# A change to a kernel

A Trainium2 kernel in Tile for eight cores. Each change is traced through the code before it is run; then its result is given, and at the end why.

## The inputs

From the reference program:

~~~python
D_MODEL = 1024
BATCH = 1
SEQ = 1024
DEPTH = 1
DEC_BATCH = 1
DEC_SEQ = 1024
PAST_LEN = 128
GRID_W = 64
GLA_HEADS = 4
GLA_DK = 64
GLA_DV = 128
GLA_KEY = GLA_HEADS * GLA_DK
GLA_VAL = GLA_HEADS * GLA_DV
GLA_RANK = 16
GLA_TAU = 16.0
GLA_CHUNK = 64
POOL_GROUPS = 4
POOL_GC = 64
POOL_WIDTH = POOL_GROUPS * POOL_GC
POOL_WINDOWS = (2, 4, 8, 16)
NA_HEADS = 4
NA_HD = 64
NA_WIDTH = NA_HEADS * NA_HD
NA_WIN_R = 8
NA_WIN_C = 16
N_BRANCH = 3
D_FF = -(-8 * D_MODEL // (3 * 256)) * 256
DEEPNORM_ALPHA = (2 * DEPTH) ** 0.25
DEEPNORM_BETA = (8 * DEPTH) ** -0.25
LN_EPS = 1e-5
RMS_EPS = 1e-6
IN_SIZES = (GLA_KEY, GLA_KEY, GLA_VAL, GLA_VAL, 2 * GLA_RANK, POOL_WIDTH, 3 * NA_WIDTH, N_BRANCH * D_MODEL)
D_IN = sum(IN_SIZES)
IN_OFFSETS = [int(v) for v in np.cumsum(IN_SIZES)[:-1]]
kernel_name = 'hybrid_gla_pool_natten_encoder'
_first_inputs = setup_float32
_narrow_inputs = setup_float32
~~~

The reference program's inputs, by name, type and shape, before any split over the cores:

~~~text
x_prompt: bfloat16 [1, 1024, 1024]
x_sample: bfloat16 [1, 1024, 1024]
w_in: bfloat16 [1, 1024, 5664]
gla_up_f: bfloat16 [1, 16, 256]
gla_up_b: bfloat16 [1, 16, 256]
gla_bias_f: bfloat16 [1, 256]
gla_bias_b: bfloat16 [1, 256]
gla_norm: bfloat16 [1, 128]
pool_w: bfloat16 [1, 4, 64, 64]
pool_scale: bfloat16 [1, 256]
na_rpb: bfloat16 [1, 4, 15, 31]
w_br_a: bfloat16 [1, 512, 1024]
w_br_b: bfloat16 [1, 256, 1024]
w_br_c: bfloat16 [1, 256, 1024]
w_out: bfloat16 [1, 1024, 1024]
ln1_g: bfloat16 [1, 1024]
ln1_b: bfloat16 [1, 1024]
w_gate: bfloat16 [1, 1024, 2816]
w_up: bfloat16 [1, 1024, 2816]
w_down: bfloat16 [1, 2816, 1024]
ln2_g: bfloat16 [1, 1024]
ln2_b: bfloat16 [1, 1024]
~~~

## The kernel

This version passes the check below. Parts that the changes do not touch are left out, as marked.

~~~python
import numpy as np
import ml_dtypes
import concourse.bass as bass
import concourse.tile as tile
from concourse import mybir
from concourse.libnrt import PhysicalAddress
from concourse.replica_groups import get_dma_mask_from_physical, logical_to_physical_core_id
BF = mybir.dt.bfloat16
F32 = mybir.dt.float32
U8 = mybir.dt.uint8
AF = mybir.ActivationFunctionType
OP = mybir.AluOpType
ALPHA = 2.0 ** 0.25
NEG = -1.0e30
KB = 1024
GROUPS = [list(range(8))]
def input_shard_spec():
    return {}
def _consts():
    ident = np.eye(128, dtype=np.float32)
    m = np.arange(128)[:, None]
    l = np.arange(128)[None, :]
    same = (m // 64) == (l // 64)
# ... lines 24 to 26 left out
    for gi, w in enumerate((2, 4, 8, 16)):
        full = np.zeros((1024, 1024), np.float32)
        for t in range(1024):
            lo = max(t - w // 2, 0)
            hi = min(t + w - w // 2, 1024)
            full[lo:hi, t] = 1.0 / (hi - lo)
            full[t, t] -= 1.0
# ... lines 34 to 41 left out
    for p in range(128):
        rq, cq = p // 16, p % 16
        for gt, g in enumerate((0, 1, 3)):
            c = 16 * g + cq
            c0 = min(max(c - 8, 0), 48)
            for ck in range(32):
                ca = starts[g] + ck
                if c0 <= ca < c0 + 16:
                    colm[p, gt, ck] = 0.0
        for half in range(2):
            r = rq + 8 * half
            r0 = min(max(r - 4, 0), 8)
            for rk in range(12):
                ra = rk + 4 * half
                if r0 <= ra < r0 + 8:
                    rowm[p, half, rk] = 0.0
    bf = lambda a: np.ascontiguousarray(a).astype(ml_dtypes.bfloat16)
    return bf(ident), maskf, maskb, bf(band.reshape(4, 128, 640)), bf(colm.reshape(128, 96)), bf(rowm.reshape(128, 24))
def kernel(tc, ins, outs):
    nc = tc.nc
    pe, act, dve, pool_e, sp = nc.tensor, nc.scalar, nc.vector, nc.gpsimd, nc.sync
    pid = nc.partition_id()
    seq = pid // 4
    hd = pid % 4
    c_ident, c_mf, c_mb, c_band, c_col, c_row = _consts()
    d_ident = nc.inline_tensor(c_ident, name="c_ident")
# ... lines 68 to 71 left out
    d_row = nc.inline_tensor(c_row, name="c_row")
    w_in = ins["w_in"]
    with tc.manual_schedule(engines={mybir.EngineType.SP, mybir.EngineType.PE}), tc.sbuf_pool(name="big", bufs=1) as sb, tc.psum_pool(name="ps", bufs=1) as ps, \
            tc.tile_pool(name="dr", bufs=1, space=bass.MemoryType.DRAM) as dr:
        def T(name, shape, dt, off):
            return sb.tile(shape, dt, name=name, offset=off)
        def PM(name):
            return ps.tile([128, 512], F32, name=name, tag="m", bufs=3)
        def PS(name):
            return ps.tile([128, 512], F32, name=name, tag="s", bufs=2)
        def PG(name):
            return ps.tile([128, 512], F32, name=name, tag="g", bufs=3)
        def PMB(name):
            return ps.tile([128, 1024], BF, name=name, tag="m", bufs=3)
        def PSB(name):
            return ps.tile([128, 1024], BF, name=name, tag="s", bufs=2)
        cur = [0]
        def A(name, shape, dt):
            n = int(np.prod(shape[1:])) * (4 if dt == F32 else 2 if dt == BF else 1)
            n = (n + 31) // 32 * 32
            t = T(name, shape, dt, cur[0])
            cur[0] += n
            return t
        ident = A("ident", [128, 128], BF)
        ones = A("ones", [128, 128], BF)
        maskf = A("maskf", [128, 128], U8)
        maskb = A("maskb", [128, 128], U8)
        band = A("band", [128, 640], BF)
        upw = A("upw", [128, 128], BF)
        gnormb = A("gnormb", [128, 1], BF)
        gnorm = A("gnorm", [128, 1], F32)
        pscb = A("pscb", [128, 1], BF)
        psc = A("psc", [128, 1], F32)
        poolw = A("poolw", [128, 128], BF)
        epsr = A("epsr", [128, 1], F32)
        mhalf = A("mhalf", [128, 1], F32)
        cmb = A("cmb", [128, 128], F32)
        cm4 = A("cm4", [128, 128], F32)
        ceps = A("ceps", [128, 2], F32)
        cb2 = A("cb2", [128, 128], BF)
        shl = A("shl", [128, 4], BF)
        g1c = A("g1c", [128, 8], F32)
        b1c = A("b1c", [128, 8], F32)
        g1cb = A("g1cb", [128, 8], BF)
        b1cb = A("b1cb", [128, 8], BF)
        small = A("small", [128, 128], F32)
        lnbc = A("lnbc", [128, 4, 1024], BF)
        assert cur[0] <= 14 * KB, cur[0]
        OFF_XO = 14 * KB
        OFF_WB = 22 * KB
        OFF_G = 54 * KB
        OFF_C = 102 * KB
        OFF_W = 117 * KB
        x_own = T("x_own", [128, 2, 1024], BF, OFF_XO)
        xoT = T("xoT", [128, 8, 256], BF, OFF_XO + 4 * KB)
        wbra = T("wbra", [128, 4, 1024], BF, OFF_WB)
        wbn = T("wbn", [128, 4, 1024], BF, OFF_WB + 8 * KB)
        wout = T("wout", [128, 8, 1024], BF, OFF_WB + 16 * KB)
        gw = [T(f"gw{j}", [128, 8, 512], BF, OFF_G + j * 8 * KB) for j in range(6)]
        tg = T("tg", [128, 24, 256], BF, OFF_C)
        xs = [T(f"xs{i}", [128, 1024], BF, OFF_W + i * 2 * KB) for i in range(8)]
        xT = T("xT", [128, 8, 1024], BF, OFF_W + 16 * KB)
        wp = T("wp", [128, 8, 704], BF, OFF_W + 32 * KB)
        M0 = OFF_W + 43 * KB
        M1 = M0 + 9 * KB
        rst = T("rst", [128, 1024], BF, M1 + 12 * KB)
        zt = dr.tile([23, 64], BF, name="zt")
        ez = T("ez", [128, 2, 12, 48], BF, M0)
        tb = T("tb", [128, 2, 3, 384], BF, M0 + 3 * KB)
        colm = T("colm", [128, 3, 32], BF, M0 + 8 * KB)
        rowm = T("rowm", [128, 2, 12], BF, M0 + 8 * KB + 256)
        zero = T("zero", [32, 64], BF, M0 + 8 * KB + 512)
        lrT = T("lrT", [128, 1024], BF, OFF_WB + 4 * KB)
        cvt = T("cvt", [128, 2048], BF, OFF_WB)
        dve.memset(cvt[0:64, 0:2], 0.0)
        warm = T("warm", [128, 512], BF, OFF_C + 12 * KB)
        dve.memset(zero[:], 0.0)
        pool_e.dma_start(out=zt[:, :], in_=zero[0:23, :])
        pool_e.dma_start(out=colm[:], in_=d_col[:, :].rearrange("p (g c) -> p g c", g=3))
        pool_e.dma_start(out=rowm[:], in_=d_row[:, :].rearrange("p (g c) -> p g c", g=2))
        pool_e.dma_start(out=zt[4:19, 47:16:-1], in_=ins["na_rpb"][0, bass.ds(hd, 1), :, :].rearrange("a r c -> (a r) c"), allow_slow_non_contiguous=True)
        dve.memset(warm[:], 0.0)
        dve.memset(upw[:], 0.0)
        dve.memset(poolw[:], 0.0)
        pw0 = PS("pw0")
        for z in range(9):
            pe.matmul(pw0[:], lhsT=warm[:, 0:128], rhs=warm[:], start=True, stop=True)
        dve.memset(lrT[96:128, :], 1.0)
        dve.memset(rst[:], 1.0)
        dve.memset(rst[0:64].rearrange("p (n l) -> p n l", l=64)[:, :, 0:1], 0.0)
        dve.memset(rst[64:128].rearrange("p (n l) -> p n l", l=64)[:, :, 63:64], 0.0)
        col = lambda ap: ap.rearrange("a d -> d a")
        pool_e.memset(mhalf[:], -0.5)
        pool_e.memset(ceps[:, 0:1], 0.0)
        pool_e.memset(ceps[:, 1:2], 1e-5)
        af = T("af", [128, 8, 128], BF, OFF_WB + 28 * KB)
        ab = T("ab", [128, 8, 128], BF, OFF_WB + 30 * KB)
        pool_e.memset(af[:], 0.0)
        pool_e.memset(ab[:], 0.0)
        def ld_wp(dst, base, n):
            src = w_in[0, :, 1536:1568] if base is None else w_in[0, :, bass.ds(hd * n + base, n)]
            sp.dma_start(out=wp[:, :, dst:dst + n], in_=src.rearrange("(k p) c -> p k c", p=128))
        def ld_first(nm):
            for i in range(8):
                if i == 4:
                    ld_wp(256, 2336, 64)
                sp.dma_start(out=xs[i][:], in_=ins[nm][0, i * 128:(i + 1) * 128, :])
        act.dma_start(out=ident[:], in_=d_ident[:, :])
        act.dma_start(out=wp[:, :, 320:352], in_=w_in[0, :, 1536:1568].rearrange("(k p) c -> p k c", p=128))
        act.preload_act_table_set("natural_log_exp_and_others")
        with tc.If(pid < 4) as cmp:
            ld_first("x_prompt")
        with cmp.Else():
            ld_first("x_sample")
        zap = zt[:, :]
        def ld_ez(half, eng):
            for a in range(8):
                src = bass.AP(zap.tensor, zap.offset + (7 - a + (4 if half == 0 else 0)) * 64 + 1, [[1, 16], [64, 12], [1, 48]])
                eng.dma_start(out=ez[a * 16:(a + 1) * 16, half], in_=src)
        ld_ez(0, pool_e)
        sp.dma_start(out=upw[64:80, 0:64], in_=ins["gla_up_f"][0, :, bass.ds(hd * 64, 64)])
        sp.dma_start(out=upw[80:96, 64:128], in_=ins["gla_up_b"][0, :, bass.ds(hd * 64, 64)])
        sp.dma_start(out=upw[96:97, 0:64], in_=ins["gla_bias_f"][:, bass.ds(hd * 64, 64)])
        sp.dma_start(out=upw[96:97, 64:128], in_=ins["gla_bias_b"][:, bass.ds(hd * 64, 64)])
        for seg in ((0, 0, 64), (64, 256, 64), (512, 512, 128), (640, 1568, 64), (384, 1824, 64), (448, 2080, 64), (128, 1024, 128)):
            ld_wp(*seg)
        sp.dma_start(out=maskf[:], in_=d_mf[:, :])
        sp.dma_start(out=maskb[:], in_=d_mb[:, :])
        sp.dma_start(out=band[:], in_=d_band[bass.ds(hd, 1)].rearrange("a p c -> (a p) c"))
        sp.dma_start(out=poolw[64:128, 0:64], in_=ins["pool_w"][0, bass.ds(hd, 1)].rearrange("a p c -> (a p) c"))
        sp.dma_start(out=pscb[0:64, :], in_=col(ins["pool_scale"][:, bass.ds(hd * 64, 64)]))
        sp.dma_start(out=gnormb[:], in_=col(ins["gla_norm"][:, :]))
        for half in range(2):
            for gt in range(3):
                o = tb[:, half, gt].rearrange("p (r c) -> p r c", c=32)
                pool_e.tensor_tensor(out=o, in0=rowm[:, half].unsqueeze(2).to_broadcast([128, 12, 32]),
                                     in1=colm[:, gt].unsqueeze(1).to_broadcast([128, 12, 32]), op=OP.add)
        dve.memset(ones[:], 1.0 / 128.0)
        dve.memset(epsr[:], 1e-6)
        pool_e.tensor_copy(out=gnorm[:], in_=gnormb[:])
        pool_e.tensor_scalar(out=gnorm[:], in0=gnorm[:], scalar1=64.0, scalar2=None, op0=OP.mult)
        pool_e.tensor_copy(out=psc[0:64, :], in_=pscb[0:64, :])
        own = bass.ds(pid * 128, 128)
        sp.dma_start(out=x_own[:, 0, :], in_=ins["x_prompt"][0, own, :])
        sp.dma_start(out=x_own[:, 1, :], in_=ins["x_sample"][0, own, :])
        for j in range(6):
            if j == 0:
                ld_ez(1, sp)
            sp.dma_start(out=gw[j][:], in_=w_in[0, :, 2592 + 512 * j:2592 + 512 * (j + 1)].rearrange("(k p) c -> p k c", p=128))
        sp.dma_start(out=wbra[:], in_=ins["w_br_a"][0].rearrange("(k p) c -> p k c", p=128))
        sp.dma_start(out=wbn[0:64], in_=ins["w_br_b"][0].rearrange("(k p) c -> p k c", p=64))
        sp.dma_start(out=wbn[64:128], in_=ins["w_br_c"][0].rearrange("(k p) c -> p k c", p=64))
        for j, nm in enumerate(("ln1_g", "ln1_b", "ln2_g", "ln2_b")):
            sp.dma_start(out=lnbc[:, j, :], in_=ins[nm][0, :].partition_broadcast(128))
        sp.dma_start(out=g1cb[:], in_=ins["ln1_g"][0, :].rearrange("(k p) -> p k", p=128), allow_slow_non_contiguous=True)
        sp.dma_start(out=b1cb[:], in_=ins["ln1_b"][0, :].rearrange("(k p) -> p k", p=128), allow_slow_non_contiguous=True)
        sp.dma_start(out=wout[:], in_=ins["w_out"][0].rearrange("(k p) c -> p k c", p=128))
        pool_e.tensor_copy(out=g1c[:], in_=g1cb[:])
        pool_e.tensor_copy(out=b1c[:], in_=b1cb[:])
        for half in range(2):
            for gt, j0 in enumerate((16, 8, 0)):
                o = tb[:, half, gt].rearrange("p (r c) -> p r c", c=32)
                pool_e.tensor_tensor(out=o, in0=ez[:, half, :, 47 - j0:(15 - j0 if j0 < 16 else None):-1], in1=o, op=OP.add)
        qq = T("qq", [128, 1024], BF, OFF_W)
        kk = T("kk", [128, 1024], BF, OFF_W + 2 * KB)
        sgo = T("sgo", [128, 1024], BF, OFF_W + 6 * KB)
        cqk = T("cqk", [128, 2048], BF, OFF_W + 8 * KB)
        vp = T("vp", [128, 8, 192], BF, OFF_W + 12 * KB)
        cqT = cqk[:, 0:1024]
        ckT = cqk[:, 1024:2048]
        cvg = cvt[0:64, :].rearrange("p (g r c) -> p g r c", g=4, r=16)
        vt = vp[:, :, 0:128]
        pin = vp[:, :, 128:192]
        starts = (0, 8, 24, 32)
        def proj(c0, m, n, pp=None, k0=0, k1=8):
            pp = pp or (PG if n else PM)(f"pp{c0}_{n}")
            for k in range(k0, k1):
                pe.matmul(pp[0:m, :], lhsT=wp[:, k, c0:c0 + m], rhs=xT[:, k, n * 512:(n + 1) * 512], start=(k == 0), stop=(k == 7))
            return pp
        hs = [slice(0, 512), slice(512, 1024)]
        la = T("la", [128, 1024], F32, M1)
        t1 = T("t1", [128, 1024], F32, M1 + 4 * KB)
        bcum = T("bcum", [128, 1024], F32, M1 + 8 * KB)
        def x_tr(i):
            o = xT[:, :, i * 128:(i + 1) * 128]
            if i % 4 == 3:
                for hf in range(2):
                    pt = (PSB if hf else PMB)(f"ptx{i}{hf}")
                    for k in range(4):
                        pe.transpose(pt[:, k * 128:(k + 1) * 128], xs[i][:, (hf * 4 + k) * 128:(hf * 4 + k + 1) * 128], ident[:])
                    (act.copy if hf else dve.tensor_copy)(out=o[:, hf * 4:hf * 4 + 4, :], in_=pt[:, 0:512].rearrange("p (k t) -> p k t", k=4))
                return
            pt = PMB(f"ptx{i}")
            for k in range(8):
                pe.transpose(pt[:, k * 128:(k + 1) * 128], xs[i][:, k * 128:(k + 1) * 128], ident[:])
            (act.copy if i % 4 == 1 else dve.tensor_copy)(out=o, in_=pt[:].rearrange("p (k t) -> p k t", k=8))
        def c_ev(n, pp):
            act.copy(out=lrT[0:96, hs[n]], in_=pp[0:96, :])
        def z_chain(n):
            pz = PS(f"pz{n}")
            pe.matmul(pz[:], lhsT=upw[:], rhs=lrT[:, hs[n]], start=True, stop=True)
            act.activation(out=t1[:, hs[n]], in_=pz[:], func=AF.Abs)
            dve.tensor_scalar(out=la[:, hs[n]], in0=pz[:], scalar1=0.0, scalar2=None, op0=OP.min)
            act.activation(out=t1[:, hs[n]], in_=t1[:, hs[n]], func=AF.Exp, scale=-1.0)
            act.activation(out=t1[:, hs[n]], in_=t1[:, hs[n]], func=AF.Ln, bias=1.0)
            dve.tensor_tensor(out=la[:, hs[n]], in0=la[:, hs[n]], in1=t1[:, hs[n]], op=OP.subtract)
            dve.tensor_tensor_scan(out=bcum[0:64, hs[n]], data0=rst[0:64, hs[n]], data1=la[0:64, hs[n]], initial=0.0, op0=OP.mult, op1=OP.add)
            rv_ = slice(n * 512 + 511, n * 512 - 1 if n else None, -1)
            dve.tensor_tensor_scan(out=bcum[64:128, rv_], data0=rst[64:128, rv_], data1=la[64:128, rv_], initial=0.0, op0=OP.mult, op1=OP.add)
        def a_ev(n, pp):
            act.activation(out=qq[0:64, hs[n]], in_=pp[0:64, :], func=AF.Copy, scale=0.125)
            dve.tensor_copy(out=kk[0:64, hs[n]], in_=pp[64:128, :])
            act.copy(out=qq[64:128, hs[n]], in_=qq[0:64, hs[n]])
            dve.tensor_copy(out=kk[64:128, hs[n]], in_=kk[0:64, hs[n]])
        for i in range(4):
            x_tr(i)
        c_ev(0, proj(256, 96, 0))
        for i in range(4, 8):
            x_tr(i)
        pool_e.memset(ckT[64:128, :], 0.0)
        z_chain(0)
        pp = proj(0, 128, 0, k1=4)
        c_ev(1, proj(256, 96, 1))
        a_ev(0, proj(0, 128, 0, pp, 4))
        z_chain(1)
        a_ev(1, proj(0, 128, 1))
        for i in range(8):
            pv = (PG if i % 2 else PM)(f"pv{i}")
            for k in range(8):
                pe.matmul(pv[:, 0:192], lhsT=xT[:, k, i * 128:(i + 1) * 128], rhs=wp[:, k, 512:704], start=(k == 0), stop=(k == 7))
            act.copy(out=vp[:, i, :], in_=pv[:, 0:192])
        ep = T("ep", [128, 1024], BF, M1 + 4 * KB)
        em = T("em", [128, 1024], BF, M1 + 6 * KB)
        dec = T("dec", [128, 16], F32, M1 + 14 * KB)
        kend = T("kend", [128, 1024], BF, M1 + 0 * KB)
        ket = T("ket", [128, 8, 128], BF, M1 + 2 * KB)
        st = T("st", [128, 16, 128], F32, M1 + 15 * KB)
        d0 = T("d0", [128, 16], F32, M1 + 14 * KB + 64)
        b3 = bcum[:].rearrange("p (n l) -> p n l", l=64)
        act.activation(out=dec[0:64], in_=b3[0:64, :, 63:64].rearrange("p n l -> p (n l)"), func=AF.Exp, scale=1.0 / 16)
        act.activation(out=dec[64:128], in_=b3[64:128, :, 0:1].rearrange("p n l -> p (n l)"), func=AF.Exp, scale=1.0 / 16)
        for n in range(2):
            act.activation(out=em[:, hs[n]], in_=bcum[:, hs[n]], func=AF.Exp, scale=-1.0 / 16)
            dve.tensor_tensor(out=kk[:, hs[n]], in0=kk[:, hs[n]], in1=em[:, hs[n]], op=OP.mult)
            dve.tensor_tensor(out=kend[:, hs[n]].rearrange("p (n l) -> p n l", l=64), in0=kk[:, hs[n]].rearrange("p (n l) -> p n l", l=64),
                              in1=dec[:, n * 8:n * 8 + 8].unsqueeze(2).to_broadcast([128, 8, 64]), op=OP.mult)
            act.activation(out=ep[:, hs[n]], in_=bcum[:, hs[n]], func=AF.Exp, scale=1.0 / 16)
            dve.tensor_tensor(out=qq[:, hs[n]], in0=qq[:, hs[n]], in1=ep[:, hs[n]], op=OP.mult)
        dve.tensor_copy(out=d0[0:64, :], in_=dec[0:64, :])
        dve.tensor_copy(out=d0[64:128, :], in_=dec[64:128, ::-1])
# ... lines 322 to 324 left out
        def g_pk():
            pk = PMB("pk")
            for i in range(8):
                pe.transpose(pk[:, i * 128:(i + 1) * 128], kend[:, i * 128:(i + 1) * 128], ident[:])
            for n in (0, 1):
                (dve.tensor_copy if n else act.copy)(out=ket[:, n * 4:n * 4 + 4].rearrange("p a b -> p (a b)"), in_=pk[:, hs[n]])
        def g_pd(q):
            pds = [PM(f"pd{q}{par}") for par in range(2)]
            top = 8 if q == 0 else 7
            for par in range(2):
                for jj in range(par, top, 2):
                    m = q * 8 + jj
                    for rows, n in ((slice(0, 64), m), (slice(64, 128), 15 - m)):
                        kr = slice(64 * (n % 2), 64 * (n % 2) + 64)
                        pe.matmul(pds[par][rows, jj // 2 * 128:jj // 2 * 128 + 128], lhsT=ket[kr, n // 2, rows], rhs=vt[kr, n // 2, :], start=True, stop=True)
            for jj in range(top):
                m = q * 8 + jj
# ... lines 342 to 344 left out
                else:
                    dve.scalar_tensor_tensor(out=st[:, m + 1, :], in0=st[:, m, :], scalar=d0[:, m:m + 1], in1=src, op0=OP.mult, op1=OP.add)
                if m % 4 == 3 or m == 14:
                    a, b = m // 4 * 4 + 1, m + 2
                    act.copy(out=sst[0:64, a:b, :], in_=st[0:64, a:b, :])
                    pool_e.tensor_copy(out=sst[64:128, 16 - b:16 - a, :], in_=st[64:128, b - 1:a - 1:-1, :])
        def d_proj(n):
            pp = proj(384, 128, n)
            act.activation(out=cqT[:, hs[n]].rearrange("p (g r c) -> p g r c", g=4, r=8), in_=pp[:].rearrange("p (r g c) -> p g r c", r=8, g=4), func=AF.Copy, scale=0.125)
            dve.tensor_copy(out=ckT[0:64, hs[n]], in_=pp[64:128, :])
        def x_oT():
            pool_e.tensor_copy(out=xoT[:, :, bass.ds(seq * 128, 128)], in_=xT[:, :, bass.ds(pid * 128, 128)])
            pt = ps.tile([128, 1024], BF, name="pto", tag="g", bufs=3)
            for k in range(8):
                pe.transpose(pt[:, k * 128:(k + 1) * 128], x_own[:, bass.ds(1 - seq, 1), k * 128:(k + 1) * 128].rearrange("p a c -> p (a c)"), ident[:])
            act.copy(out=xoT[:, :, bass.ds((1 - seq) * 128, 128)], in_=pt[:].rearrange("p (k t) -> p k t", k=8))
        tgo = T("tgo", [128, 1024], BF, OFF_C + 12 * KB)
        def og_proj(n):
            pp = proj(128, 128, n)
            act.activation(out=tgo[:, hs[n]], in_=pp[:], func=AF.Tanh, scale=0.5)
            dve.scalar_tensor_tensor(out=sgo[:, hs[n]], in0=tgo[:, hs[n]], scalar=1.0, in1=pp[:], op0=OP.add, op1=OP.mult)
        def g_pf(q4):
            pf = PS(f"pf{q4}")
            pb = PS(f"pb{q4}")
            for jj in range(4):
                i = q4 * 4 + jj
                ts_ = slice(i * 128, (i + 1) * 128)
                pe.matmul(pf[:, jj * 128:(jj + 1) * 128], lhsT=kk[0:64, ts_], rhs=qq[0:64, ts_], start=True, stop=True)
                pe.matmul(pb[:, jj * 128:(jj + 1) * 128], lhsT=kk[64:128, ts_], rhs=qq[64:128, ts_], start=True, stop=True)
            dve.copy_predicated(out=af[:, q4 * 4:q4 * 4 + 4, :], mask=maskf[:].unsqueeze(1).to_broadcast([128, 4, 128]),
                                data=pf[:].rearrange("p (a b) -> p a b", a=4))
            dve.copy_predicated(out=ab[:, q4 * 4:q4 * 4 + 4, :], mask=maskb[:].unsqueeze(1).to_broadcast([128, 4, 128]),
                                data=pb[:].rearrange("p (a b) -> p a b", a=4))
            for t in (af[:, q4 * 4:q4 * 4 + 4, :],):
                pool_e.tensor_tensor(out=t, in0=t, in1=ab[:, q4 * 4:q4 * 4 + 4, :], op=OP.add)
        packa = T("packa", [128, 8, 128], BF, OFF_W + 86 * KB)
        packb = T("packb", [128, 8, 128], BF, OFF_W + 88 * KB)
# ... lines 382 to 385 left out
        def g_po(q4):
            p = PM(f"po{q4}")
            for jj in range(4):
                i = q4 * 4 + jj
                sl = slice(jj * 128, (jj + 1) * 128)
                pe.matmul(p[:, sl], lhsT=vt[:, i, :], rhs=af[:, i, :], start=True, stop=False)
                for c in range(2):
                    n = 2 * i + c
                    pe.matmul(p[:, jj * 128 + c * 64:jj * 128 + (c + 1) * 64], lhsT=sst[:, n, :],
                              rhs=qq[:, n * 64:(n + 1) * 64], start=False, stop=(c == 1))
            act.activation(out=osq[:, hs[q4]], in_=p[:], func=AF.Square)
            pos[q4] = p
        def g_pr():
            pr = PM("pr")
            for i in range(8):
                pe.matmul(pr[:, i:i + 1], lhsT=osq[:, i * 128:(i + 1) * 128], rhs=ones[:, 0:1], start=True, stop=True)
            msq = small[:, 64:72]
            act.activation(out=msq, in_=pr[:, 0:8], func=AF.Identity, bias=epsr[:])
            pool_e.tensor_tensor(out=msq, in0=msq, in1=mhalf[:].to_broadcast([128, 8]), op=OP.pow)
            for i in range(8):
                if i % 2:
                    act.activation(out=dg[:, i, :], in_=ident[:], func=AF.Copy, scale=small[:, 64 + i:65 + i])
                else:
                    dve.tensor_scalar(out=dg[:, i, :], in0=ident[:], scalar1=small[:, 64 + i:65 + i], scalar2=None, op0=OP.mult)
            prs[0] = prs[1] = pr
        def g_out(q4):
            pr, p = prs[q4], pos[q4]
            pe.matmul(pr[:], lhsT=ones[:], rhs=dg[:, q4 * 4:q4 * 4 + 4, :].rearrange("p a b -> p (a b)"), start=True, stop=True)
            dve.scalar_tensor_tensor(out=rs[:, hs[q4]], in0=pr[:], scalar=gnorm[:], in1=sgo[:, hs[q4]], op0=OP.mult, op1=OP.mult)
            dve.tensor_tensor(out=packa[:, q4 * 4:q4 * 4 + 4, :], in0=p[:].rearrange("p (a b) -> p a b", a=4),
                              in1=rs[:, hs[q4]].rearrange("p (a b) -> p a b", a=4), op=OP.mult)
        gst = [0, None]
        def fill(cnt):
            for _ in range(cnt):
# ... lines 420 to 424 left out
                if r == 0:
                    gst[1] = PG(f"pg{cb2}")
                pg = gst[1]
                pe.matmul(pg[:, r // 8 * 256:(r // 8 + 1) * 256], lhsT=gw[cb // 4][:, k, (cb % 4) * 128:(cb % 4 + 1) * 128],
                          rhs=xoT[:, k, :], start=(k == 0), stop=(k == 7))
                if r == 15:
                    act.activation(out=tg[:, cb2 * 2:cb2 * 2 + 2, :].rearrange("p a b -> p (a b)"), in_=pg[:], func=AF.Tanh, scale=0.5)
                gst[0] += 1
        vn = T("vn", [128, 17 * 64], BF, M1 + 12 * KB - 128)
        nmx = T("nmx", [128, 32], F32, M1 + 14 * KB + 128)
        pr_ = [T(f"P{z}", [128, 384], BF, M1 + 4 * KB + z * 768) for z in range(4)]
        prT = [T(f"PT{z}", [128, 3, 128], BF, o_) for z, o_ in enumerate((M1 + 7 * KB, M1 + 10 * KB, M1 + 10 * KB + 768, OFF_W + 40 * KB))]
        ck3 = ckT.rearrange("p (r c) -> p r c", c=64)
        sneg = [T(f"sneg{z}", [128, 384], F32, OFF_W + 32 * KB + z * 1536) for z in range(4)]
        S_ = {}
        def n_v():
            pvn = PSB("pvn")
            ck3 = ckT.rearrange("p (r c) -> p r c", c=64)
            for g in range(4):
                for rg in range(4):
                    pe.transpose(pvn[:, (g * 4 + rg) * 64:(g * 4 + rg + 1) * 64],
                                 cvg[:, g, rg * 4:rg * 4 + 4, :].rearrange("p a b -> p (a b)"), ident[0:64, 0:64])
            act.copy(out=vn[:, 64:], in_=pvn[:])
            pool_e.memset(vn[:, 0:64], 0.0)
        def n_s(z):
            half, g = z // 4, z % 4
            gt = (0, 1, 1, 2)[g]
            S = PS(f"S{z}")
            rk0 = 4 * half
            pe.matmul(S[:, 0:384], lhsT=cqT[:, z * 128:(z + 1) * 128],
                      rhs=ck3[:, rk0:rk0 + 12, starts[g]:starts[g] + 32], start=True, stop=True)
            mx = nmx[:, z * 2:z * 2 + 1]
            sm = nmx[:, z * 2 + 1:z * 2 + 2]
            sb_ = sneg[z % 4]
            dve.tensor_tensor_reduce(out=sb_[:], in0=S[:, 0:384], in1=tb[:, half, gt, :], scale=-1.0, scalar=3.0e38, op0=OP.add, op1=OP.min, accum_out=mx)
            P = pr_[z % 4]
            PT = prT[z % 4]
            act.activation(out=P[:], in_=sb_[:], func=AF.Exp, bias=mx, scale=-1.0, accum_out=sm)
            dve.reciprocal(out=sm, in_=sm)
            dve.tensor_scalar(out=P[:], in0=P[:], scalar1=sm, scalar2=None, op0=OP.mult)
            S_[z] = (S, P, PT)
        def n_t(z):
            S, P, PT = S_[z]
            ptp = S[:].bitcast(BF)
            for c in range(3):
                pe.transpose(ptp[:, c * 128:(c + 1) * 128], P[:, c * 128:(c + 1) * 128], ident[:])
            dve.tensor_copy(out=PT[:].rearrange("p a b -> p (a b)"), in_=ptp[:, 0:384])
        def n_o(z):
            half, g = z // 4, z % 4
            S, P, PT = S_[z]
            for c in range(3):
                pe.matmul(S[:, 384:512], lhsT=vn[:, (g * 4 + half + c) * 64:(g * 4 + half + c + 2) * 64], rhs=PT[:, c, :],
                          start=(c == 0), stop=(c == 2))
            o = packb[64:128, half * 4:half * 4 + 4, :].rearrange("p a (r c) -> p (a r) c", r=2)[:, :, g * 16:g * 16 + 16]
            act.copy(out=o, in_=S[64:128, 384:512].rearrange("p (r c) -> p r c", r=8))
        pmT = T("pmT", [128, 1024], BF, M0)
        def p_q(q4):
            pq = PM(f"pq{q4}")
            for jj in range(4):
                i = q4 * 4 + jj
                srcs = [(i, 0 if i == 0 else 2 if i == 7 else 1)]
                if i > 0:
                    srcs.append((i - 1, 3))
                if i < 7:
                    srcs.append((i + 1, 4))
                for z, (ii, bm) in enumerate(srcs):
                    pe.matmul(pq[:, jj * 128:(jj + 1) * 128], lhsT=vp[:, ii, 64:192], rhs=band[:, bm * 128:(bm + 1) * 128],
                              start=(z == 0), stop=(z == len(srcs) - 1))
            act.copy(out=pmT[:, hs[q4]], in_=pq[:])
        def p_w(q4):
            pw = PM(f"pw{q4}")
            pe.matmul(pw[:], lhsT=poolw[:], rhs=pmT[:, hs[q4]], start=True, stop=True)
            act.activation(out=packb[0:64, q4 * 4:q4 * 4 + 4, :], in_=pw[0:64, :].rearrange("p (a b) -> p a b", a=4),
                           func=AF.Identity, scale=psc[0:64, :])
        lr3 = lrT[0:64, :].rearrange("p (r c) -> p r c", c=64)
        for g in range(4):
            pool_e.tensor_copy(out=cvg[:, g], in_=lr3[:, :, starts[g]:starts[g] + 32])
        d_proj(0)
        g_pk()
        g_pf(0)
        x_oT()
        og_proj(0)
        g_pf(1)
        g_pd(0)
        og_proj(1)
        n_v()
        d_proj(1)
        g_pd(1)
        fill(8)
        n_s(0)
# ... lines 515 to 568 left out
        def ld_wd(c):
            n = 4 if c < 5 else 2
            sp.dma_start(out=wd[c][:], in_=ins["w_down"][0, c * 512:c * 512 + n * 128, :].rearrange("(k p) c -> p k c", p=128))
        def ld_gu(c):
            n = 512 if c < 5 else 256
            for (t_, nm) in ((wg[c], "w_gate"), (wu[c], "w_up")):
                sp.dma_start(out=t_[:], in_=ins[nm][0, :, c * 512:c * 512 + n].rearrange("(k p) c -> p k c", p=128))
        for c in range(3):
            ld_wd(c)
        fence = dr.tile([1, 64], BF, name="fence")
        sp.dma_start(out=fence[0:1, 0:32], in_=recva[0:1, 0, 0:32])
        sp.dma_start(out=fence[0:1, 32:64], in_=recvb[0:1, 0, 0:32])
# ... lines 581 to 585 left out
        def br_a(d2):
            pa = bps[d2, 0] = (PG if d2 % 2 else PM)(f"pa{d2}")
            for u in range(2):
                dsl = slice((d2 * 2 + u) * 128, (d2 * 2 + u + 1) * 128)
                for h in range(4):
                    pe.matmul(pa[:, u * 256:(u + 1) * 256], lhsT=wbra[:, h, dsl], rhs=rva[:, h], start=(h == 0), stop=(h == 3))
        def br_bc(d2):
            PX = PG if d2 % 2 else PM
            pb_, pc = bps[d2, 1], bps[d2, 2] = PX(f"pbb{d2}"), PX(f"pc{d2}")
            for u in range(2):
                dsl = slice((d2 * 2 + u) * 128, (d2 * 2 + u + 1) * 128)
                for h in range(4):
                    pe.matmul(pb_[:, u * 256:(u + 1) * 256], lhsT=wbn[0:64, h, dsl], rhs=rvb[0:64, h], start=(h == 0), stop=(h == 3))
                    pe.matmul(pc[:, u * 256:(u + 1) * 256], lhsT=wbn[64:128, h, dsl], rhs=rvb[64:128, h], start=(h == 0), stop=(h == 3))
        def br_ev(d2, order, e1, e2):
            md = mT[:, d2 * 2:d2 * 2 + 2, :].rearrange("p a b -> p (a b)")
            us = [um[(d2 % 2) * 2][:], um[(d2 % 2) * 2 + 1][:], md]
            for z, br in enumerate(order):
                tgs = tg[:, br * 8 + d2 * 2:br * 8 + d2 * 2 + 2, :].rearrange("p a b -> p (a b)")
                dve.scalar_tensor_tensor(out=us[z], in0=tgs, scalar=1.0, in1=bps[d2, br][:], op0=OP.add, op1=OP.mult)
                if z == 1:
                    e1.tensor_tensor(out=us[0], in0=us[0], in1=us[1], op=OP.add)
            e2.tensor_tensor(out=md, in0=us[0], in1=md, op=OP.add)
        br_a(0)
        br_bc(0)
# ... lines 611 to 630 left out
        x1T = [T(f"x1T{b}", [128, 8, 128], BF, OFF_C + 11264 + b * 2048) for b in range(2)]
        every = [T(f"every0{n}", [128, 8, 512], BF, OFF_WB + n * 8 * KB) for n in range(2)]
        evB = [T(f"evB{j}", [128, 8, 256], BF, OFF_WB + j * 4 * KB) for j in range(4)]
        xh = [T(f"xh{b}", [128, 1024], BF, OFF_XO + 4 * KB + b * 2 * KB) for b in range(2)]
        mv = small
        pows = []
        epi = []
        def ln_stats(tin, base, eps):
            for n in range(2):
                dve.bn_stats(out=mv[:, base + n * 6:base + n * 6 + 6], in_=tin[:, n * 512:(n + 1) * 512])
            dve.bn_aggr(out=mv[:, base + 12:base + 14], in_=mv[:, base:base + 12])
            epi.append(dve.tensor_scalar(out=mv[:, base + 14:base + 15], in0=mv[:, base + 13:base + 14], scalar1=eps, scalar2=None, op0=OP.add))
            pows.append(pool_e.tensor_tensor(out=mv[:, base + 15:base + 16], in0=mv[:, base + 14:base + 15], in1=mhalf[:], op=OP.pow))
            return mv[:, base + 12:base + 13], mv[:, base + 15:base + 16]
        tln = [T(f"tln{b}", [128, 1024], F32, OFF_WB + 24 * KB + b * 4 * KB) for b in range(1)]
        tlB = [T(f"tlB{j}", [128, units[j][3]], F32, OFF_WB + 28 * KB + uo[j] * 4) for j in range(3)]
        x1 = [T(f"x1_{b}", [128, 1024], F32, OFF_WB + 16 * KB + b * 4 * KB) for b in range(1)]
# ... lines 648 to 667 left out
        def w_mm(b, ks):
            for n in range(2):
                if ks[0] == 0:
                    pws[b, n] = (PG if b and n == 0 else PM)(f"pwo{b}{n}")
                for k in ks:
                    pe.matmul(pws[b, n][:], lhsT=mT[:, k, b * 128:(b + 1) * 128], rhs=wout[:, k, n * 512:(n + 1) * 512], start=(k == 0), stop=(k == 7))
        w_mm(0, range(6))
        w_mm(0, range(6, 8))
        def ln1(b):
            for n in range(2):
                pw = pws[b, n]
                dve.scalar_tensor_tensor(out=tl0[b][:, n * 512:(n + 1) * 512], in0=x_own[:, b, n * 512:(n + 1) * 512], scalar=2 * ALPHA, in1=pw[:], op0=OP.mult, op1=OP.add)
            mu, rstd = ln_stats(tl0[b], b * 16, 4e-5)
            for n in range(2):
                cs = slice(n * 512, (n + 1) * 512)
                dve.tensor_scalar(out=xh[b][:, cs], in0=tl0[b][:, cs], scalar1=mu, scalar2=rstd, op0=OP.subtract, op1=OP.mult)
# ... lines 684 to 693 left out
        for j, (t0, M, G, W) in enumerate(units):
# ... lines 695 to 725 left out
                def gu(gi, u, ks):
                    us = slice(u * 128, (u + 1) * 128)
                    f = grp[gi][0] + u
                    fs = slice(f % 4 * 128, f % 4 * 128 + 128)
                    for pp, ww in zip(pgs[gi], (wg[f4], wu[f4])):
                        for k in ks:
                            pe.matmul(pp[:, us], lhsT=ww[:, k, fs], rhs=x1T[b][:, k, :], start=(k == 0), stop=(k == 7))
# ... lines 733 to 762 left out
                def ln2(n):
                    cs = slice(n * 512, (n + 1) * 512)
                    dve.scalar_tensor_tensor(out=tln[0][:, cs], in0=tln[0][:, cs], scalar=mu, in1=lnbc[:, 2, cs], op0=OP.subtract, op1=OP.mult)
                    return dve.scalar_tensor_tensor(out=yb[0][:, cs], in0=tln[0][:, cs], scalar=rstd, in1=lnbc[:, 3, cs], op0=OP.mult, op1=OP.add)
# ... lines 767 to 795 left out
        def b_fin(j):
            W = units[j][3]
# ... lines 798 to 859 left out
~~~

## The check

Each version is built for the chip and then run in the instruction-level simulator with its race detector on. The run must end, and the outputs must be finite and agree with the reference within bounds. A version can fail by a data race, a semaphore race, a deadlock, NaN or inf, wrong values, a read of memory that it has not written, or a refusal by the build. The simulator fills memory that was never written with NaN and refuses most reads of bytes that still belong to an earlier tile. Tile gives a tile its slot at its first write; tiles of one tag take their slots in the order in which the code first writes them, while other ready work may be reordered; a deadlock over slots is found when the kernel is built. The race detector takes semaphore waits and drains, with what follows from them, as order. Queue order serves between TensorE's matmuls and transposes, except in the row-tile case below; on another engine it does not order a compute instruction's write after an earlier compute instruction's read, whatever the distance. It also counts as data races, when nothing orders them, two engines on one PSUM bank and 32-partition quadrant, reads included; two matmuls from different row tiles of one tiling mode into one bank and quadrant; and two Pool instructions in which different Q7 cores both read or both write the same 16 partitions, the cores being counted from each operand's start partition. A wait on an engine's compute instruction covers its earlier compute instructions. Most reads of SBUF or PSUM bytes last written under another tensor's name are refused, padding included.

## Change 1, to the kernel above

~~~diff
--- before.py
+++ after.py
@@ -104,6 +104,8 @@
         psc = A("psc", [128, 1], F32)
         poolw = A("poolw", [128, 128], BF)
         epsr = A("epsr", [128, 1], F32)
+        zbb = A("zbb", [128, 1], BF)
+        zb = A("zb", [128, 1], F32)
         mhalf = A("mhalf", [128, 1], F32)
         cmb = A("cmb", [128, 128], F32)
         cm4 = A("cm4", [128, 128], F32)
@@ -141,9 +143,11 @@
         colm = T("colm", [128, 3, 32], BF, M0 + 8 * KB)
         rowm = T("rowm", [128, 2, 12], BF, M0 + 8 * KB + 256)
         zero = T("zero", [32, 64], BF, M0 + 8 * KB + 512)
-        lrT = T("lrT", [128, 1024], BF, OFF_WB + 4 * KB)
-        cvt = T("cvt", [128, 2048], BF, OFF_WB)
-        dve.memset(cvt[0:64, 0:2], 0.0)
+        lrT = T("lrT", [128, 2, 128], BF, OFF_WB + 5 * KB)
+        cvT = T("cvT", [128, 512], BF, OFF_WB + 4 * KB)
+        cvt = T("cvt", [128, 1024], BF, OFF_WB)
+        for t_ in (lrT[:, 0, 0:2], cvT[:, 0:2], cvt[:, 0:2]):
+            dve.memset(t_, 0.0)
         warm = T("warm", [128, 512], BF, OFF_C + 12 * KB)
         dve.memset(zero[:], 0.0)
         pool_e.dma_start(out=zt[:, :], in_=zero[0:23, :])
@@ -152,15 +156,14 @@
         pool_e.dma_start(out=zt[4:19, 47:16:-1], in_=ins["na_rpb"][0, bass.ds(hd, 1), :, :].rearrange("a r c -> (a r) c"), allow_slow_non_contiguous=True)
         dve.memset(warm[:], 0.0)
         dve.memset(upw[:], 0.0)
+        col = lambda ap: ap.rearrange("a d -> d a")
         dve.memset(poolw[:], 0.0)
         pw0 = PS("pw0")
         for z in range(9):
             pe.matmul(pw0[:], lhsT=warm[:, 0:128], rhs=warm[:], start=True, stop=True)
-        dve.memset(lrT[96:128, :], 1.0)
         dve.memset(rst[:], 1.0)
         dve.memset(rst[0:64].rearrange("p (n l) -> p n l", l=64)[:, :, 0:1], 0.0)
         dve.memset(rst[64:128].rearrange("p (n l) -> p n l", l=64)[:, :, 63:64], 0.0)
-        col = lambda ap: ap.rearrange("a d -> d a")
         pool_e.memset(mhalf[:], -0.5)
         pool_e.memset(ceps[:, 0:1], 0.0)
         pool_e.memset(ceps[:, 1:2], 1e-5)
@@ -174,11 +177,19 @@
         def ld_first(nm):
             for i in range(8):
                 if i == 4:
-                    ld_wp(256, 2336, 64)
+                    ld_wp(0, 0, 64)
+                    ld_wp(64, 256, 64)
                 sp.dma_start(out=xs[i][:], in_=ins[nm][0, i * 128:(i + 1) * 128, :])
         act.dma_start(out=ident[:], in_=d_ident[:, :])
         act.dma_start(out=wp[:, :, 320:352], in_=w_in[0, :, 1536:1568].rearrange("(k p) c -> p k c", p=128))
         act.preload_act_table_set("natural_log_exp_and_others")
+        act.dma_start(out=upw[0:16, 0:64], in_=ins["gla_up_f"][0, :, bass.ds(hd * 64, 64)])
+        act.dma_start(out=upw[16:32, 64:128], in_=ins["gla_up_b"][0, :, bass.ds(hd * 64, 64)])
+        act.dma_start(out=zbb[0:64, :], in_=col(ins["gla_bias_f"][:, bass.ds(hd * 64, 64)]))
+        act.dma_start(out=zbb[64:128, :], in_=col(ins["gla_bias_b"][:, bass.ds(hd * 64, 64)]))
+        for g in range(1, 4):
+            dve.tensor_copy(out=upw[32 * g:32 * g + 32, :], in_=upw[0:32, :])
+        dve.tensor_copy(out=zb[:], in_=zbb[:])
         with tc.If(pid < 4) as cmp:
             ld_first("x_prompt")
         with cmp.Else():
@@ -189,11 +200,7 @@
                 src = bass.AP(zap.tensor, zap.offset + (7 - a + (4 if half == 0 else 0)) * 64 + 1, [[1, 16], [64, 12], [1, 48]])
                 eng.dma_start(out=ez[a * 16:(a + 1) * 16, half], in_=src)
         ld_ez(0, pool_e)
-        sp.dma_start(out=upw[64:80, 0:64], in_=ins["gla_up_f"][0, :, bass.ds(hd * 64, 64)])
-        sp.dma_start(out=upw[80:96, 64:128], in_=ins["gla_up_b"][0, :, bass.ds(hd * 64, 64)])
-        sp.dma_start(out=upw[96:97, 0:64], in_=ins["gla_bias_f"][:, bass.ds(hd * 64, 64)])
-        sp.dma_start(out=upw[96:97, 64:128], in_=ins["gla_bias_b"][:, bass.ds(hd * 64, 64)])
-        for seg in ((0, 0, 64), (64, 256, 64), (512, 512, 128), (640, 1568, 64), (384, 1824, 64), (448, 2080, 64), (128, 1024, 128)):
+        for seg in ((512, 512, 128), (640, 1568, 64), (256, 2336, 64), (384, 1824, 64), (448, 2080, 64), (128, 1024, 128)):
             ld_wp(*seg)
         sp.dma_start(out=maskf[:], in_=d_mf[:, :])
         sp.dma_start(out=maskb[:], in_=d_mb[:, :])
@@ -239,7 +246,7 @@
         vp = T("vp", [128, 8, 192], BF, OFF_W + 12 * KB)
         cqT = cqk[:, 0:1024]
         ckT = cqk[:, 1024:2048]
-        cvg = cvt[0:64, :].rearrange("p (g r c) -> p g r c", g=4, r=16)
+        cvg = cvt[:].rearrange("p (g r c) -> p g r c", g=4, r=8)
         vt = vp[:, :, 0:128]
         pin = vp[:, :, 128:192]
         starts = (0, 8, 24, 32)
@@ -265,16 +272,32 @@
             for k in range(8):
                 pe.transpose(pt[:, k * 128:(k + 1) * 128], xs[i][:, k * 128:(k + 1) * 128], ident[:])
             (act.copy if i % 4 == 1 else dve.tensor_copy)(out=o, in_=pt[:].rearrange("p (k t) -> p k t", k=8))
-        def c_ev(n, pp):
-            act.copy(out=lrT[0:96, hs[n]], in_=pp[0:96, :])
-        def z_chain(n):
+        def lr_proj(n):
+            pl = PG(f"pl{n}")
+            for k in range(8):
+                for g in range(4):
+                    t0 = n * 512 + g * 128
+                    pe.matmul(pl[32 * g:32 * g + 32, 0:128], lhsT=wp[:, k, 320:352], rhs=xT[:, k, t0:t0 + 128],
+                              start=(k == 0), stop=(k == 7), tile_position=(0, 32 * g))
+            act.copy(out=lrT[:, n, :], in_=pl[:, 0:128])
+        def cv_proj():
+            pc = PM("pcv")
+            for k in range(8):
+                for h in range(2):
+                    pe.matmul(pc[64 * h:64 * h + 64, :], lhsT=wp[:, k, 256:320], rhs=xT[:, k, hs[h]],
+                              start=(k == 0), stop=(k == 7), tile_position=(0, 64 * h))
+            act.copy(out=cvT[:], in_=pc[:])
+        def z_log(n):
             pz = PS(f"pz{n}")
-            pe.matmul(pz[:], lhsT=upw[:], rhs=lrT[:, hs[n]], start=True, stop=True)
-            act.activation(out=t1[:, hs[n]], in_=pz[:], func=AF.Abs)
-            dve.tensor_scalar(out=la[:, hs[n]], in0=pz[:], scalar1=0.0, scalar2=None, op0=OP.min)
+            for g in range(4):
+                rows = slice(32 * g, 32 * g + 32)
+                pe.matmul(pz[:, g * 128:(g + 1) * 128], lhsT=upw[rows, :], rhs=lrT[rows, n, :], start=True, stop=True, tile_position=(32 * g, 0))
+            act.activation(out=t1[:, hs[n]], in_=pz[:], func=AF.Abs, bias=zb[:])
+            dve.tensor_scalar(out=la[:, hs[n]], in0=pz[:], scalar1=zb[:], scalar2=0.0, op0=OP.add, op1=OP.min)
             act.activation(out=t1[:, hs[n]], in_=t1[:, hs[n]], func=AF.Exp, scale=-1.0)
             act.activation(out=t1[:, hs[n]], in_=t1[:, hs[n]], func=AF.Ln, bias=1.0)
             dve.tensor_tensor(out=la[:, hs[n]], in0=la[:, hs[n]], in1=t1[:, hs[n]], op=OP.subtract)
+        def z_scan(n):
             dve.tensor_tensor_scan(out=bcum[0:64, hs[n]], data0=rst[0:64, hs[n]], data1=la[0:64, hs[n]], initial=0.0, op0=OP.mult, op1=OP.add)
             rv_ = slice(n * 512 + 511, n * 512 - 1 if n else None, -1)
             dve.tensor_tensor_scan(out=bcum[64:128, rv_], data0=rst[64:128, rv_], data1=la[64:128, rv_], initial=0.0, op0=OP.mult, op1=OP.add)
@@ -285,16 +308,20 @@
             dve.tensor_copy(out=kk[64:128, hs[n]], in_=kk[0:64, hs[n]])
         for i in range(4):
             x_tr(i)
-        c_ev(0, proj(256, 96, 0))
+        lr_proj(0)
+        pp = proj(0, 128, 0, PG("ppa0"), 0, 4)
+        z_log(0)
+        proj(0, 128, 0, pp, 4)
         for i in range(4, 8):
             x_tr(i)
         pool_e.memset(ckT[64:128, :], 0.0)
-        z_chain(0)
-        pp = proj(0, 128, 0, k1=4)
-        c_ev(1, proj(256, 96, 1))
-        a_ev(0, proj(0, 128, 0, pp, 4))
-        z_chain(1)
-        a_ev(1, proj(0, 128, 1))
+        lr_proj(1)
+        a_ev(0, pp)
+        z_scan(0)
+        pp = proj(0, 128, 1, None, 0, 4)
+        z_log(1)
+        a_ev(1, proj(0, 128, 1, pp, 4))
+        z_scan(1)
         for i in range(8):
             pv = (PG if i % 2 else PM)(f"pv{i}")
             for k in range(8):
@@ -441,9 +468,9 @@
             pvn = PSB("pvn")
             ck3 = ckT.rearrange("p (r c) -> p r c", c=64)
             for g in range(4):
-                for rg in range(4):
-                    pe.transpose(pvn[:, (g * 4 + rg) * 64:(g * 4 + rg + 1) * 64],
-                                 cvg[:, g, rg * 4:rg * 4 + 4, :].rearrange("p a b -> p (a b)"), ident[0:64, 0:64])
+                for rr in range(2):
+                    pe.transpose(pvn[:, (g * 2 + rr) * 128:(g * 2 + rr + 1) * 128],
+                                 cvg[:, g, rr * 4:rr * 4 + 4, :].rearrange("p a b -> p (a b)"), ident[:])
             act.copy(out=vn[:, 64:], in_=pvn[:])
             pool_e.memset(vn[:, 0:64], 0.0)
         def n_s(z):
@@ -473,7 +500,9 @@
             half, g = z // 4, z % 4
             S, P, PT = S_[z]
             for c in range(3):
-                pe.matmul(S[:, 384:512], lhsT=vn[:, (g * 4 + half + c) * 64:(g * 4 + half + c + 2) * 64], rhs=PT[:, c, :],
+                rg = half + c
+                blk = g * 4 + rg % 2 * 2 + rg // 2
+                pe.matmul(S[:, 384:512], lhsT=vn[:, blk * 64:(blk + 2) * 64], rhs=PT[:, c, :],
                           start=(c == 0), stop=(c == 2))
             o = packb[64:128, half * 4:half * 4 + 4, :].rearrange("p a (r c) -> p (a r) c", r=2)[:, :, g * 16:g * 16 + 16]
             act.copy(out=o, in_=S[64:128, 384:512].rearrange("p (r c) -> p r c", r=8))
@@ -496,7 +525,8 @@
             pe.matmul(pw[:], lhsT=poolw[:], rhs=pmT[:, hs[q4]], start=True, stop=True)
             act.activation(out=packb[0:64, q4 * 4:q4 * 4 + 4, :], in_=pw[0:64, :].rearrange("p (a b) -> p a b", a=4),
                            func=AF.Identity, scale=psc[0:64, :])
-        lr3 = lrT[0:64, :].rearrange("p (r c) -> p r c", c=64)
+        cv_proj()
+        lr3 = cvT[:].rearrange("p (r c) -> p r c", c=64)
         for g in range(4):
             pool_e.tensor_copy(out=cvg[:, g], in_=lr3[:, :, starts[g]:starts[g] + 32])
         d_proj(0)
~~~

### Trace

1. The hunks, in order.
   - `zbb` and `zb` join the constants area.
   - `lrT` becomes `[128, 2, 128]` at OFF_WB+5K, `cvT` (1 KiB) is new at +4K, and `cvt` shrinks to 2 KiB. Three small memsets touch them first.
   - `col` moves up, and the ones rows of `lrT` go.
   - `ld_first` loads wp columns 0:128 instead of 256:320, and 256:320 moves to the later segments.
   - `upw` and the biases load on the ACT queue. `upw` is replicated to four 32-row groups, and `zb` is cast.
   - `cvg` becomes 128 partitions by (4, 8, 32).
   - `c_ev`/`z_chain` become `lr_proj`, `cv_proj`, `z_log` and `z_scan` with explicit `tile_position`. Tags touched: g, m, s.
   - The call order changes.
   - `n_v` does 8 transposes, and `n_o` gets a new block index.
   - `cv_proj()` runs before the `cvg` copies.

2. Does the constants area still fit in 14 KiB? In bytes: ident 256, ones 256, masks 256, band 1280, upw 256 (2304). Then gnormb, gnorm, pscb, psc 128 (2432), poolw 256, epsr, zbb, zb, mhalf 128 (2816). cmb and cm4 1024, ceps 32, cb2 256, shl 32 (4160). g1c, b1c, g1cb, b1cb 128, small 512, lnbc 8192 (12992). 12992 ≤ 14336, so the assert holds.

3. Placement under OFF_WB: cvt takes +0 to +2K, cvT +4K to +5K, lrT +5K to +5.5K. `wbra` spans +0 to +8K, and its DMA stands earlier in the code than the evictions into these tiles. `for t_ in (lrT[:, 0, 0:2], cvT[:, 0:2], cvt[:, 0:2])` first-writes all three before that DMA, so they hold the space and `wbra` comes after their release. SP stalls there on the `cvg` copies, whose inputs need x, wp and PE, with copies on ACT and DVE; the x and wp loads precede `wbra` on SP. No cycle shows in the printed lines.

4. `upw`: the memset zeroes it. DMAs write rows 0:16 columns 0:64 and rows 16:32 columns 64:128. Then `upw[32 * g:32 * g + 32, :]` for g = 1, 2, 3 copies rows 0:32, zeros included. Every row is written before its matmul, and Tile orders these by the tracked accesses. `zbb[0:64]` and `zbb[64:128]` cover all 128 partitions before the cast to fp32.

5. Bias arithmetic: previously the ones row added it inside the matmul. Now `func=AF.Abs, bias=zb[:]` gives |pz+b|, and `op0=OP.add, op1=OP.min` with `scalar1=zb[:]`, `scalar2=0.0` gives min(pz+b, 0). The same log-sigmoid results. An fp32 `[P, 1]` operand beside an immediate is legal by the Trainium skill's Vector page on scalar operands.

6. `lr_proj(0)`: for each k, g = 0..3 write `pl[32g:32g+32, 0:128]`, K = 128, M = 32, at (0, 32g). Are four column tiles in one bank a conflict? The skill's PSUM page lets different column tiles access one bank on disjoint partitions. Each `start=(k == 0)` clears only its own quadrant, so the interleaved groups do not disturb each other. `cv_proj` with M = 64 at (0, 64h) touches quadrants 0-1 and 2-3 likewise. `lrT[:, n, :]` then holds token group g on rows 32g, which agrees with `z_log`'s `lrT[rows, n, :]` and output columns g*128.

7. `z_log(0)`: `pz = PS("pz0")` is one bank. The loop issues four matmuls, among them:
   - g=0: `lhsT=upw[0:32, :]`, out `pz[:, 0:128]`, tile (0,0);
   - g=1: rows 32:64, out `pz[:, 128:256]`, tile (32,0);
   - g=3: rows 96:128, out `pz[:, 384:512]`, tile (96,0).

   Each has K = 32 and M = 128, so each writes partitions 0-127, that is all four quadrants, of the same 2 KiB bank. These are four different row tiles of one tiling mode. Can queue order serve? The check exempts exactly this: between TensorE instructions it serves except across row tiles. Disjoint columns do not help, since the collision goes by bank and quadrant. The Trainium skill's PSUM page says two TensorE writes from different row tiles of one tiling mode into one bank × quadrant raise the collision error, or give silently wrong values when small.

8. Is anything between those four matmuls an order? The loop body holds only `pe.matmul`. All read `lrT[:, n, :]` after one eviction, so they share the same producer; nothing on another engine stands between g and g+1. Tile gives two such TensorE instructions that write one bank of one tile only queue order and leaves row tiles to the author. So the pair g=0, g=1 is unordered. It recurs in `z_log(1)`.

9. Is this merely how the passing code works elsewhere? `g_pf` puts row halves 0:64 and 64:128 into separate banks `pf` and `pb`. `br_bc` uses separate `pb_` and `pc`. In the printed part of `g_pd`, bank `pds[par]` takes rows 0:64 from n = m and rows 64:128 from n = 15-m. For par = 0, n = 0, 2.. is always row half 0 for quadrants 0-1, and n = 15, 13.. always half 1 for quadrants 2-3. One row tile per bank and quadrant is kept there; `z_log` breaks it.

10. Remaining places.
    - g-tag rotation: pl0, ppa0, pl1, then the n=1 projection reuses pl0's slot, which its copy has emptied. ppa0 stays open over `x_tr(4..7)`, which use tags m and s only.
    - `n_v`: transposed block (g*2+rr)*128 + h*64 holds rows 8h+4rr, so row group rg = 2h+rr sits at block g*4 + rg%2*2 + rg//2, which is `blk`. For z=0, c=1: rg=1, blk=2. Last, z=7, c=2: rg=3, blk=15, columns 960:1088, the end of `vn`. Correct, with the 64-column shift putting the data on outputs 64:128.
    - `cvg` per g copies 8 rows by 32 columns on matching partitions of `cvT`, all written by `act.copy(out=cvT[:], in_=pc[:])`.

11. Weighing: values, space, slots and layouts agree in the printed lines. The left-out parts of `fill`, `g_pd` and the others do not bear on `z_log`. The one fault is certain on every schedule: four row tiles write one bank and all its quadrants with no wait between. The forecast is a data race reported at `pz0`, between the g=0 and g=1 matmuls.

Verdict before the run: it fails with a data race (chance of passing: 5 in 100).

### Result

The version failed with a data race.

~~~text
concourse.bass_interp.WorkerRaceCondition: Worker process crashed during simulation: 1 (exit code 1), 2 (exit code 1), 3 (exit code 1), 4 (exit code 1), 5 (exit code 1), 6 (exit code 1), 7 (exit code 1), 8 (exit code 1)
Worker 1 raised bass_rust.PsumBankConflict: PSUM bank conflict (core 0): PE WRITE(pz0_387) and the earlier PE WRITE(pz0_387) both use PSUM bank 0, partitions 0-31, and nothing orders them: the earlier instruction is PE instruction #156 and engine PE is only synchronized with PE instructions through #146. PSUM collision: two Tensor Engine matmuls from different row tiles (stationary operands at SBUF partitions 0 and 32, tiling mode 32x128) write the same PSUM bank quadrant (partitions 0-127 and 0-127) without ordering. The PE array runs different row tiles of one tiling mode concurrently; on tr [cut]
Prior Instruction I-388 :  PE Matmult wait:S[Activation_88]>=3 out=[dt.float32@pz0_387_set:[[512, 128], [1, 128]]] in=[dt.bfloat16@lrT_166_set:[[256, 32], [1, 128]], dt.bfloat16@upw_116_set:[[128, 32], [1, 128]]] start_tensor_calc=True stop_tensor_calc=True tile_size=(32, 128) tile_position=(0, 0) ldweights=False  layer=timed_kernel
Current Instruction I-389 :  PE Matmult out=[dt.float32@pz0_387_set+128:[[512, 128], [1, 128]]] in=[dt.bfloat16@lrT_166_set+8192:[[256, 32], [1, 128]], dt.bfloat16@upw_116_set+4096:[[128, 32], [1, 128]]] start_tensor_calc=True stop_tensor_calc=True tile_size=(32, 128) tile_position=(32, 0) ldweights=False  layer=timed_kernel
Prior Instruction Traceback:
File "kernel.py", line 313, in kernel
z_log(0)
File "kernel.py", line 294, in z_log
pe.matmul(pz[:, g * 128:(g + 1) * 128], lhsT=upw[rows, :], rhs=lrT[rows, n, :], start=True, stop=True, tile_position=(32 * g, 0))
~~~

## Trying a fix

Steps 7 and 8 found this fault: I-388 and I-389 are the g=0 and g=1 matmuls of `z_log(0)`, row tiles at partitions 0 and 32 writing `pz0` in bank 0 unordered. The repair gives all four K = 128, with `upw` zero outside each group's rows.

~~~diff
--- before.py
+++ after.py
@@ -98,5 +98,5 @@
         maskb = A("maskb", [128, 128], U8)
         band = A("band", [128, 640], BF)
-        upw = A("upw", [128, 128], BF)
+        upw = A("upw", [128, 512], BF)
         gnormb = A("gnormb", [128, 1], BF)
         gnorm = A("gnorm", [128, 1], F32)
@@ -189,5 +189,5 @@
         act.dma_start(out=zbb[64:128, :], in_=col(ins["gla_bias_b"][:, bass.ds(hd * 64, 64)]))
         for g in range(1, 4):
-            dve.tensor_copy(out=upw[32 * g:32 * g + 32, :], in_=upw[0:32, :])
+            dve.tensor_copy(out=upw[32 * g:32 * g + 32, g * 128:(g + 1) * 128], in_=upw[0:32, 0:128])
         dve.tensor_copy(out=zb[:], in_=zbb[:])
         with tc.If(pid < 4) as cmp:
@@ -291,6 +291,6 @@
             pz = PS(f"pz{n}")
             for g in range(4):
-                rows = slice(32 * g, 32 * g + 32)
-                pe.matmul(pz[:, g * 128:(g + 1) * 128], lhsT=upw[rows, :], rhs=lrT[rows, n, :], start=True, stop=True, tile_position=(32 * g, 0))
+                gs = slice(g * 128, (g + 1) * 128)
+                pe.matmul(pz[:, gs], lhsT=upw[:, gs], rhs=lrT[:, n, :], start=True, stop=True)
             act.activation(out=t1[:, hs[n]], in_=pz[:], func=AF.Abs, bias=zb[:])
             dve.tensor_scalar(out=la[:, hs[n]], in0=pz[:], scalar1=zb[:], scalar2=0.0, op0=OP.add, op1=OP.min)
~~~

All four matmuls of both `z_log` calls now use the whole array, so no row tiles remain there and queue order serves. The memset zeroes the other rows of each block, and `lrT[:, n, :]` is fully written and finite, so the values stay. The constants grow by 768 bytes, from 12992 to 13760, below 14336. What remains is a second fault behind the first, perhaps in the new `cvT` path or the left-out lines; the printed ones show none. Chance of passing: 86 in 100.

The patched version passed the check.

The run confirms that full-array matmuls under queue order remove the conflict in both `z_log` calls, and that the race hid no second fault the check can see; the patched version was not run on a chip. This cures the fault, since the row tiles are gone and no wait was added. Given up are the row tiles of `z_log` and 768 bytes of constants. The column tiles stay. The printed lines show no other place to mend.

## Why change 1 failed

The rule that decides is that queue order does not serve between TensorE writes from different row tiles of one tiling mode into one PSUM bank and quadrant. It comes from the check and the Trainium skill's PSUM page. Before the change `z_chain` used one full-array matmul, so there was no second row tile.

A chip would be harmed too: that page measured error 1004 for such writes at 4 or more fp32 columns per matmul, and here each writes 128 (this kernel on a chip: not run).

The trace in hindsight. The trace's forecast was right: step 7 decided it, and step 8 closed the escape.

Step 3 is false in "SP stalls there on the `cvg` copies". `wbra` covers +0 to +8K, hence `cvt` too, and the last printed readers of `cvt` are the `n_v` transposes of `cvg`, so its release comes later. That does not touch the verdict. The patched version keeps this placement and passed, so the slot doubt closes.

The sum 12992 in step 2 recounts. The column tiles of step 6 and the `blk` order of step 10 stand unchanged in the patched version. Step 9 read `g_pd` from its printed part only.

To carry over. When a change splits a matmul into row tiles by `tile_position`, check that no two row tiles of one tiling mode write the same PSUM bank and quadrant unordered; disjoint columns and queue order do not protect them.
